# A change to a kernel

A Trainium2 kernel in Tile for eight cores. Each change is traced through the code before it is run; then its result is given, and at the end why.

## The inputs

From the reference program:

~~~python
D_MODEL = 1024
BATCH = 1
SEQ = 512
DEPTH = 2
CHUNK = 64
LEFT_CHUNKS = 8
BAND_CHUNKS = LEFT_CHUNKS + 1
BAND_LEN = BAND_CHUNKS * CHUNK
HEAD_DIM = 64
MIX_A_WIDTH = D_MODEL // 2
MIX_B_WIDTH = D_MODEL - MIX_A_WIDTH
A_HEADS = MIX_A_WIDTH // HEAD_DIM
MAX_REL = 2 * CHUNK
SSM_GROUP = 16
SSM_GROUPS = MIX_B_WIDTH // SSM_GROUP
SSM_STATE = 64
DT_MIN = 1e-3
DT_MAX = 1e-1
C_WIDTH = D_MODEL
C_HEADS = C_WIDTH // HEAD_DIM
SB_BLOCK = 128
D_FF = -(-8 * D_MODEL // (3 * 256)) * 256
DEEPNORM_ALPHA = (2 * DEPTH) ** 0.25
DEEPNORM_BETA = (8 * DEPTH) ** -0.25
LN_EPS = 1e-5
N_EVEN = (DEPTH + 1) // 2
N_ODD = DEPTH // 2
EVEN_IN = 3 * MIX_A_WIDTH + MIX_B_WIDTH
ODD_IN = 3 * C_WIDTH
kernel_name = "hybrid_chunkattn_s5_stickbreak_deepnorm"
~~~

The reference program's inputs, by name, type and shape, before any split over the cores:

~~~text
x: bfloat16 [1, 512, 1024]
even_w_in: bfloat16 [1, 1024, 2048]
even_rel_bias: bfloat16 [1, 8, 257]
ssm_lambda_re: bfloat16 [1, 32, 64]
ssm_lambda_im: bfloat16 [1, 32, 64]
ssm_b_re: bfloat16 [1, 32, 64, 16]
ssm_b_im: bfloat16 [1, 32, 64, 16]
ssm_c_re: bfloat16 [1, 32, 16, 64]
ssm_c_im: bfloat16 [1, 32, 16, 64]
ssm_d: bfloat16 [1, 32, 16]
ssm_log_dt: bfloat16 [1, 32]
ssm_glu_w: bfloat16 [1, 512, 512]
ssm_glu_b: bfloat16 [1, 512]
even_w_out: bfloat16 [1, 1024, 1024]
odd_w_in: bfloat16 [1, 1024, 3072]
odd_w_out: bfloat16 [1, 1024, 1024]
ffn_w1: bfloat16 [2, 1024, 2816]
ffn_w3: bfloat16 [2, 1024, 2816]
ffn_w2: bfloat16 [2, 2816, 1024]
ln_mix_g: bfloat16 [2, 1024]
ln_mix_b: bfloat16 [2, 1024]
ln_ffn_g: bfloat16 [2, 1024]
ln_ffn_b: bfloat16 [2, 1024]
~~~

## The kernel

This version passes the check below.

~~~python
import contextlib
import math
from concourse import mybir
import concourse.bass as bass
BF = mybir.dt.bfloat16
F32 = mybir.dt.float32
AF = mybir.ActivationFunctionType
OP = mybir.AluOpType
AX = mybir.AxisListType
RG = [list(range(8))]
ALPHA = 4 ** 0.25
EPS = 1e-5
TB = 256
NBLK = 2
TO = 32
TWO_PI = 2.0 * math.pi
MAGIC = 12582912.0
def input_shard_spec():
    ax = ("core_a", "core_b", "hbm")
    return {
        "even_rel_bias": (None, ax, None),
        "ssm_lambda_re": (None, ax, None),
        "ssm_lambda_im": (None, ax, None),
        "ssm_b_re": (None, ax, None, None),
        "ssm_b_im": (None, ax, None, None),
        "ssm_c_re": (None, ax, None, None),
        "ssm_c_im": (None, ax, None, None),
        "ssm_d": (None, ax, None),
        "ssm_log_dt": (None, ax),
        "ffn_w1": (None, None, ax),
        "ffn_w3": (None, None, ax),
        "ffn_w2": (None, ax, None),
    }
def kernel(tc, ins, outs):
    nc = tc.nc
    with contextlib.ExitStack() as es:
        _body(tc, nc, ins, outs, es)
def _body(tc, nc, ins, outs, es):
    wp = es.enter_context(tc.sbuf_pool(name="wp", bufs=1))
    ap_ = es.enter_context(tc.sbuf_pool(name="act", bufs=1))
    rp = es.enter_context(tc.sbuf_pool(name="rot", bufs=2))
    pp = es.enter_context(tc.psum_pool(name="ps", bufs=8))
    dp = es.enter_context(tc.tile_pool(name="dram", bufs=1, space=bass.MemoryType.DRAM))
    def W(shape, dt, name, tag=None):
        return wp.tile(shape, dt, name=name, tag=tag or name)
    def A(shape, dt, name):
        return ap_.tile(shape, dt, name=name)
    def R(shape, dt, tag):
        return rp.tile(shape, dt, name=tag, tag=tag)
    def B2(shape, dt, name, tag):
        return ap_.tile(shape, dt, name=name, tag=tag, bufs=2)
    def PS(name="ps"):
        return pp.tile([128, 512], F32, name=name, tag="ps")
    def PSB(name="psb"):
        return pp.tile([128, 1024], BF, name=name, tag="ps")
    pe, ve, ac, gp, sp = nc.tensor, nc.vector, nc.scalar, nc.gpsimd, nc.sync
    ET = mybir.EngineType
    x_t2 = [B2([128, 2, 1024], BF, f"x_tm{i}", "part") for i in range(2)]
    x_tm = [x_t2[i // 2][:, i % 2, :] for i in range(4)]
    win = W([128, 8, 4, 64], BF, "win")
    dtl = W([128, 2, 2], BF, "dtl")
    lam = W([128, 2, 2], BF, "lam")
    bnat = W([128, 2, 3, 16], BF, "bnat")
    cnat = W([64, 2, 2, 64], BF, "cnat")
    ext = dp.tile([1, 512], BF, name="ext")
    dcb = W([64, 1], BF, "dcb")
    dgd = W([64, 64], BF, "dgd")
    tb = W([128, 384], BF, "tb")
    wout0 = W([128, 8, 1024], BF, "wout0")
    glu = W([128, 8, 512], BF, "glu", "sh8b")
    prow = W([128, 128], BF, "prow")
    ident = W([128, 128], BF, "ident")
    jrev = W([128, 128], BF, "jrev")
    ntri = W([128, 128], BF, "ntri")
    nall = W([128, 128], BF, "nall")
    dmask = W([128, 128], BF, "dmask")
    mean_w = W([128, 128], BF, "mean_w")
    NP, NR = 9, 64
    NA = NP + NR
    io2 = W([128, 2, NA], F32, "io2")
    offc = W([128, 2, NA], F32, "offc")
    onez = W([128, 2, 2], F32, "onez")
    hw = W([128, 2, 2, 9, 4, 16], BF, "hw", "sh5")
    gw = W([128, 2, 2, 8, 4, 16], BF, "gw")
    kst = W([128, 8, 64], BF, "kst")
    sh4 = [128, 2, 2, 64]
    rho = A(sh4, F32, "rho")
    xs = A(sh4, BF, "xs")
    xT = W([128, 8, 512], BF, "xT", "sh8a")
    q1 = A([128, 2, 512], BF, "q1")
    k1 = A([128, 512], BF, "k1")
    v1 = A([128, 4, 128], BF, "v1")
    w1, w3, w2 = [], [], []
    L1 = {}
    EXW = dict(c0=TO, h0=8 * TO, f0=8 * TO, h1=8 * TO, c1=TO, h2=8 * TO, f1=8 * TO, h3=8 * TO)
    bufs = {n: [A([128, 8, w], BF, f"{n}{b}") for b in range(NBLK)] for n, w in EXW.items() if n not in ("f1", "h3")}
    bufs["f1"], bufs["h3"] = bufs["f0"], bufs["h0"]
    ccs = {}
    @contextlib.contextmanager
    def exchange(names):
        with tc.collective(replica_groups=RG, sems=2 * len(names),
                           shared_outs=[t[:] for n in names for t in bufs[n]]) as cc:
            for i, n in enumerate(names):
                for b in range(NBLK):
                    ccs[(n, b)] = (cc, cc.sems[2 * i + b])
            yield
    def send(name, b, src, kind):
        dst = bufs[name][b]
        kw = {"a2a": dict(rearrange="R p S f -> S p R f"), "ag": dict(repeat="R p f -> S p R f")}[kind]
        cc, sem = ccs[(name, b)]
        inc = cc.remote_dma_broadcast_einops(dst[:], src, remote_sem=sem, **kw)
        cc.wait_inc(sem, inc, acquire=[dst[:]])
    es.enter_context(exchange(list(EXW)))
    front = tc.manual_schedule(engines={ET.PE, ET.Activation, ET.DVE, ET.Pool, ET.SP})
    front.__enter__()
    sp.dma_start(out=x_t2[0][:], in_=ins["x"][0, 0:256, :].rearrange("(h p) n -> p h n", p=128))
    pid_s = nc.sync.partition_id()
    ac.preload_act_table_set("exp_and_others")
    ld = ins["ssm_log_dt"][0:1, 0:4]
    for ri, nme in enumerate(("ssm_lambda_re", "ssm_lambda_im")):
        ac.dma_start(out=lam[:, ri, :].unsqueeze(2),
                     in_=ins[nme][0].rearrange("(s g) p -> (g p) s", s=2).unsqueeze(2),
                     allow_slow_non_contiguous=True)
    ac.dma_start(out=dtl[:].rearrange("p s g -> p (s g)"), in_=bass.AP(tensor=ld.tensor, offset=ld.offset, ap=[[0, 128], [1, 4]]))
    win_v = ins["even_w_in"][0].rearrange("(k p) n -> p k n", p=128)
    sp.dma_start(out=win[:, :, 3, :], in_=win_v[:, :, bass.ds(pid_s * 64 + 1536, 64)])
    sp.dma_start(out=x_t2[1][:], in_=ins["x"][0, 256:512, :].rearrange("(h p) n -> p h n", p=128))
    for j in range(3):
        sp.dma_start(out=win[:, :, j, :], in_=win_v[:, :, bass.ds(pid_s * 64 + 512 * j, 64)])
    gp.memset(ident[:], 0.0)
    gp.affine_select(out=ident[:], in_=ident[:], compare_op=OP.not_equal, fill=1.0, base=0,
                     pattern=[[-1, 128]], channel_multiplier=1)
    gp.iota(io2[:, :, 0:NP], pattern=[[0, 2], [1, NP]], base=0, channel_multiplier=0, allow_small_or_imprecise_dtypes=True)
    gp.iota(io2[:, :, NP:NA], pattern=[[0, 2], [8, NR]], base=8, channel_multiplier=0, allow_small_or_imprecise_dtypes=True)
    for ri, bn in enumerate(("ssm_b_re", "ssm_b_im")):
        gp.dma_start(out=bnat[:, :, 1 + ri, :], in_=ins[bn][0].rearrange("(s g) p i -> (g p) s i", s=2))
    for ri, cn in enumerate(("ssm_c_im", "ssm_c_re")):
        for dup in range(2):
            gp.dma_start(out=cnat[:, ri, dup, :], in_=ins[cn][0].rearrange("g i p -> (g i) p"))
    rel = ins["even_rel_bias"][0, 0:1, :]
    gp.dma_start(out=ext[0:1, 0:257], in_=rel)
    gp.dma_start(out=ext[0:1, 257:512].unsqueeze(2),
                 in_=bass.AP(tensor=rel.tensor, offset=rel.offset + 256, ap=[[257, 1], [0, 255], [1, 1]]),
                 allow_slow_non_contiguous=True)
    pid_g = nc.gpsimd.partition_id()
    gp.memset(jrev[:], 0.0)
    gp.affine_select(out=jrev[:], in_=jrev[:], compare_op=OP.not_equal, fill=1.0, base=-127,
                     pattern=[[1, 128]], channel_multiplier=1)
    warm = W([128, 512], BF, "warm")
    ve.memset(warm[:], 0.0)
    def warm_pe(n):
        ps = PS("warm_ps")
        for _ in range(n):
            pe.matmul(ps[:, :], lhsT=warm[:, 0:128], rhs=warm[:], start=True, stop=True)
    ve.memset(offc[:, 0, :], 0.25)
    ve.memset(offc[:, 1, :], 0.0)
    ve.memset(onez[:, 0, :], 1.0)
    ve.memset(onez[:, 1, :], 0.0)
    ve.memset(gw[:], 0.0)
    ve.memset(hw[:], 0.0)
    ve.memset(prow[:], 0.0)
    ve.memset(mean_w[:], 1.0 / 1024)
    ve.memset(kst[0:64, 0, :], 0.0)
    ve.memset(xs[:], 0.0)
    ve.memset(rho[:], 0.0)
    dsk = ins["ssm_d"][0].rearrange("g (i o) -> (g i) o", o=1)
    sp.dma_start(out=dcb[:], in_=dsk)
    e0 = ext[0:1, :]
    sp.dma_start(out=tb[:], in_=bass.AP(tensor=e0.tensor, offset=e0.offset + 1, ap=[[1, 128], [1, 384]]))
    for c in range(2):
        sp.dma_start(out=glu[64:128, 4 * c:4 * c + 4, :], in_=ins["ssm_glu_w"][0].rearrange("(r p) n -> p r n", p=64)[:, 4 * c:4 * c + 4, :])
    wo_v = ins["even_w_out"][0].rearrange("(h r p) n -> h p r n", h=2, p=64)
    for c in range(2):
        for h in range(2):
            sp.dma_start(out=wout0[64 * h:64 * h + 64, 4 * c:4 * c + 4, :], in_=wo_v[h, :, 4 * c:4 * c + 4, :])
    for j, nme in enumerate(("ln_mix_g", "ln_mix_b", "ln_ffn_g", "ln_ffn_b")):
        sp.dma_start(out=prow[16 * j:16 * j + 16, :], in_=ins[nme][:, :].rearrange("l (k p) -> (l k) p", p=128))
    sp.dma_start(out=prow[64:68, :], in_=ins["ssm_glu_b"][0:1, :].rearrange("o (r p) -> (o r) p", p=128))
    def gate_dma(t):
        gp.memset(t, 0.0)
    def load_ffn(l):
        a, b, c_ = (W(sh, BF, f"{n}_{l}", tg if l else None) for sh, n, tg in (
            ([128, 8, 352], "w1", "sh8b"), ([128, 8, 352], "w3", "sh5"), ([128, 3, 1024], "w2", "sh8a")))
        if l:
            for t in (a, b, c_):
                gate_dma(t[0:1, 0:2, 0:1])
        for t, n in ((a, "ffn_w1"), (b, "ffn_w3")):
            for c in range(2):
                sp.dma_start(out=t[:, 4 * c:4 * c + 4, :],
                             in_=ins[n][l].rearrange("(k p) n -> p k n", p=128)[:, 4 * c:4 * c + 4, :])
        for k in range(3):
            kk = 128 if k < 2 else 96
            sp.dma_start(out=c_[0:kk, k, :], in_=ins["ffn_w2"][l, 128 * k:128 * k + kk, :])
        w1.append(a); w3.append(b); w2.append(c_)
    def load_mix1(part):
        if part == 0:
            win1 = L1["win"] = W([128, 8, 3, 128], BF, "win1")
            gate_dma(win1[0:1, 0, :, 0:1])
            for j in range(3):
                sp.dma_start(
                    out=win1[:, :, j, :],
                    in_=ins["odd_w_in"][0, :, bass.ds(pid_s * 128 + 1024 * j, 128)].rearrange("(k p) n -> p k n", p=128))
        else:
            wout1 = L1["wout"] = W([128, 8, 1024], BF, "wout1")
            gate_dma(wout1[0:1, :, 0:1])
            for c in range(4):
                sp.dma_start(out=wout1[:, 2 * c:2 * c + 2, :],
                             in_=ins["odd_w_out"][0].rearrange("(r p) n -> p r n", p=128)[:, 2 * c:2 * c + 2, :])
    load_ffn(0)
    dt = W([128, 2], F32, "dt")
    for g2 in range(2):
        ps = slice(64 * g2, 64 * g2 + 64)
        ac.activation(dt[ps, :], dtl[ps, :, g2], AF.Exp)
    ldt = W([128, 2], F32, "ldt")
    th = W([128, 2], F32, "th")
    thn = W([128, 2], F32, "thn")
    ve.scalar_tensor_tensor(th[:], lam[:, 1, :], 1.0 / TWO_PI, dt[:], OP.mult, OP.mult)
    ve.tensor_tensor(ldt[:], lam[:, 0, :], dt[:], OP.mult)
    ve.tensor_scalar(thn[:], th[:], MAGIC, MAGIC, OP.add, OP.subtract)
    mag = W([128, 2, NP], F32, "mag")
    for s in range(2):
        ac.activation(mag[:, s, :], io2[:, 0, 0:NP], AF.Exp, scale=ldt[:, s:s + 1])
    l2 = W([128, 2, 2], F32, "l2")
    ve.tensor_tensor(l2[:], lam[:], lam[:], OP.mult)
    ve.tensor_tensor(th[:], th[:], thn[:], OP.subtract)
    den = W([128, 2], F32, "den")
    ve.tensor_tensor(den[:], l2[:, 0, :], l2[:, 1, :], OP.add)
    ang = W([128, 2, 2, NA], F32, "ang")
    angn = W([128, 2, 2, NA], F32, "angn")
    for s in range(2):
        ve.scalar_tensor_tensor(ang[:, s], io2[:], th[:, s:s + 1], offc[:], OP.mult, OP.add)
    ve.reciprocal(den[:], den[:])
    ve.tensor_scalar(angn[:], ang[:], MAGIC, MAGIC, OP.add, OP.subtract)
    lod = W([128, 3, 2], F32, "lod")
    ve.tensor_tensor(lod[:, 0:2, :], lam[:], den[:].unsqueeze(1).broadcast_to([128, 2, 2]), OP.mult)
    ve.tensor_tensor(ang[:], ang[:], angn[:], OP.subtract)
    tr = W([128, 2, 2, NA], F32, "tr")
    ac.activation(tr[:], ang[:], AF.Sin, scale=6.283184)
    ve.tensor_scalar(lod[:, 2, :], lod[:, 1, :], -1.0, None, OP.mult)
    def x_transpose(i):
        pt = PSB("xt_ps")
        for k in range(8):
            pe.transpose(pt[:, 128 * k:128 * k + 128], x_tm[i][:, 128 * k:128 * k + 128], ident[:])
        return pt[:].rearrange("p (k t) -> p k t", k=8)
    warm_pe(8)
    xt_src = [x_transpose(i) for i in range(2)]
    warm_pe(4)
    ve.tensor_copy(xT[:, :, 0:128], xt_src[0])
    ac.copy(xT[:, :, 128:256], xt_src[1])
    pwr = W([128, 2, 2, NP], F32, "pwr")
    ve.tensor_tensor(pwr[:], tr[:, :, :, 0:NP], mag[:].unsqueeze(2).broadcast_to([128, 2, 2, NP]), OP.mult)
    e1 = W([128, 2, 2], F32, "e1")
    ve.tensor_tensor(e1[:], pwr[:, :, :, 1].rearrange("p s r -> p r s"), onez[:], OP.subtract)
    f1 = W([128, 2, 2], F32, "f1")
    f2 = W([128, 2, 2], F32, "f2")
    ve.tensor_tensor(f1[:], e1[:], lod[:, 0, :].unsqueeze(1).broadcast_to([128, 2, 2]), OP.mult)
    ve.tensor_tensor(f2[:, 0, :], e1[:, 1, :], lod[:, 1, :], OP.mult)
    ve.tensor_tensor(f2[:, 1, :], e1[:, 0, :], lod[:, 2, :], OP.mult)
    ve.tensor_tensor(f1[:], f1[:], f2[:], OP.add)
    xt_src += [x_transpose(2), x_transpose(3)]
    ac.copy(xT[:, :, 256:384], xt_src[2])
    ve.tensor_copy(xT[:, :, 384:512], xt_src[3])
    warm_pe(4)
    ct_ps = PSB("ct_ps")
    for ri in range(2):
        pe.transpose(ct_ps[:, 64 * ri:64 * ri + 64], cnat[:, ri, :, :].rearrange("q d p -> q (d p)"), ident[0:64, 0:64])
    for s in range(2):
        gp.tensor_scalar(rho[:, s, :, 1:64], rho[:, s, :, 1:64], mag[:, s, 8:9], None, OP.add)
    u_ps = PS("u")
    xv = xT[:].rearrange("p k (c a j) -> p k j a c", a=4, j=2)
    for j in range(2):
        for k in range(8):
            pe.matmul(u_ps[64 * (1 - j):64 * (1 - j) + 64, 0:256], lhsT=win[:, k, 3, :], rhs=xv[:, k, j],
                      start=(k == 0), stop=(k == 7))
    cT = W([128, 2, 3, 16], F32, "cT")
    for s in range(2):
        for g2 in range(2):
            ac.copy(cT[64 * g2:64 * g2 + 64, s, 0:2, :],
                           ct_ps[64 * g2:64 * g2 + 64, 0:128].rearrange("p (r g i) -> p r g i", r=2, g=4)[:, :, 2 * s + g2, :])
    shb = [128, 2, 2, 16]
    fb = [f1[:, ri, :].unsqueeze(2).unsqueeze(3).broadcast_to(shb) for ri in range(2)]
    b1 = W(shb, F32, "b1")
    b2 = W(shb, F32, "b2")
    bb = W([128, 2, 3, 16], F32, "bb")
    ve.tensor_scalar(bnat[:, :, 0, :], bnat[:, :, 2, :], -1.0, None, OP.mult)
    ve.tensor_tensor(b1[:], bnat[:, :, 1:3, :], fb[0], OP.mult)
    ve.tensor_tensor(b2[:], bnat[:, :, 0:2, :], fb[1], OP.mult)
    ve.tensor_tensor(bb[:, :, 0:2, :], b1[:], b2[:], OP.add)
    ve.tensor_scalar(bb[:, :, 2, :], bb[:, :, 0, :], -1.0, None, OP.mult)
    def powers(eng, dst, first, second, n, s, tag, eng0=None):
        sh = [128, 2, n, 16]
        t = []
        for v, ri in ((first, 0), (second, 1)):
            o = rp.tile(sh, F32, name="pw", tag=f"pw_{tag}{ri}{s}", bufs=1)
            (eng0 or eng if ri == 0 else eng).tensor_tensor(o[:], v.unsqueeze(2).broadcast_to(sh),
                              pwr[:, s, ri, 0:n].unsqueeze(1).unsqueeze(3).broadcast_to(sh), OP.mult)
            t.append(o)
        for g2 in range(2):
            ps = slice(64 * g2, 64 * g2 + 64)
            eng.tensor_tensor(dst[ps, s, :, :, 2 * s + g2, :], t[0][ps], t[1][ps], OP.subtract)
    gp.tensor_tensor(dgd[:], ident[0:64, 0:64], dcb[:].broadcast_to([64, 64]), OP.mult)
    gp.tensor_scalar(cT[:, :, 2, :], cT[:, :, 0, :], -1.0, None, OP.mult)
    hv1 = (cT[:, 1, 1:3, :], cT[:, 1, 0:2, :])
    for s in range(2):
        powers(ve, gw, bb[:, s, 0:2, :], bb[:, s, 1:3, :], 8, s, "g")
    powers(gp, hw, cT[:, 0, 1:3, :], cT[:, 0, 0:2, :], 9, 0, "h")
    gp.memset(tb[0:64, 0:64], -1e30)
    powers(gp, hw, *hv1, 9, 1, "h", ve)
    uT = A([128, 4, 64], BF, "uT")
    ac.copy(uT[:], u_ps[:, 0:256].rearrange("p (a c) -> p a c", a=4))
    gT = W([128, 4, 4, 128], BF, "gT")
    s_ps = PS("s_ps")
    def g_transpose(sr):
        gt_ps = PSB("gt_ps")
        for a in range(4):
            pe.transpose(gt_ps[:, 128 * a:128 * a + 128],
                         gw[:, sr // 2, sr % 2, 6 - 2 * a:8 - 2 * a].rearrange("p k g i -> p (k g i)"), ident[:])
        (ve.tensor_copy if sr % 2 else ac.copy)(gT[:, sr], gt_ps[:, 0:512].rearrange("p (a n) -> p a n", a=4))
    def s_mm(sr):
        for a in range(4):
            pe.matmul(s_ps[:, 64 * sr:64 * sr + 64], lhsT=gT[:, sr, a, :], rhs=uT[:, a, :], start=(a == 0), stop=(a == 3))
    qk_ps = PS("qk")
    for k in range(8):
        pe.matmul(qk_ps[:, :], lhsT=win[:, k, 0:2, :], rhs=xT[:, k, :], start=(k == 0), stop=(k == 7))
    qT = A([64, 512], BF, "qT")
    kT = A([64, 512], BF, "kT")
    for sr in range(4):
        g_transpose(sr)
    ac.mul(qT[:], qk_ps[0:64, :], 0.125)
    ac.copy(kT[:], qk_ps[64:128, :])
    ac.preload_act_table_set("exp_and_others")
    for sr in range(4):
        s_mm(sr)
    cat0 = [A([128, 8, TO], BF, f"cat0_{b}") for b in range(NBLK)]
    at = [dict() for _ in range(4)]
    def scores(i):
        nk = 128 * (i + 1)
        s_ = at[i]["s"] = PS("s0")
        for kt in range(i + 1):
            d = min(i - kt, 2)
            pe.matmul(s_[:, 128 * kt:128 * kt + 128], lhsT=tb[:, 128 * d:128 * d + 128], rhs=jrev[:],
                      start=(kt == 0), stop=False, skip_group_check=True)
        pe.matmul(s_[:, 0:nk], lhsT=qT[:, 128 * i:128 * i + 128], rhs=kT[:, 0:nk], start=False, stop=True,
                  skip_group_check=True)
    def maxes(i):
        nm = at[i]["nm"] = R([128, 1], F32, "nm")
        ve.tensor_reduce(nm[:], at[i]["s"][:, 0:128 * (i + 1)], AX.X, OP.max, negate=True)
    def exps(i):
        nk = 128 * (i + 1)
        p_ = at[i]["p"] = R([128, 512], BF, "p0")
        ssum = at[i]["sum"] = R([128, 1], F32, "ssum")
        ac.activation(p_[:, 0:nk], at[i]["s"][:, 0:nk], AF.Exp, bias=at[i]["nm"][:], accum_out=ssum[:])
    def norm(i):
        ssum = at[i]["sum"]
        ve.reciprocal(ssum[:], ssum[:])
        dg = at[i]["dg"] = R([128, 128], BF, "dg")
        ve.tensor_scalar(dg[:], ident[:], ssum[:], None, OP.mult)
    def p_trans(i, eng):
        nk = 128 * (i + 1)
        pt = PS("pt")
        for kt in range(i + 1):
            pe.matmul(pt[:, 128 * kt:128 * kt + 128], lhsT=at[i]["p"][:, 128 * kt:128 * kt + 128], rhs=at[i]["dg"][:],
                      start=True, stop=True)
        pT = at[i]["pT"] = R([128, 512], BF, "pT")
        if eng is ac:
            ac.copy(pT[:, 0:nk], pt[:, 0:nk])
        else:
            ve.tensor_copy(pT[:, 0:256], pt[:, 0:256])
            ac.copy(pT[:, 256:nk], pt[:, 256:nk])
    def att_out(i, eng):
        o_ = PS("o0")
        for kt in range(i + 1):
            pe.matmul(o_[0:64, 0:128], lhsT=v0[:, kt, :], rhs=at[i]["pT"][:, 128 * kt:128 * kt + 128], start=(kt == 0), stop=(kt == i))
        dst = cat0[i // 2][0:64].rearrange("p s t -> p (s t)")[:, 128 * (i % 2):128 * (i % 2) + 128]
        (ac.copy if eng is ac else eng.tensor_copy)(dst, o_[0:64, 0:128])
    res = []
    K = {}
    I32 = mybir.dt.int32
    def ln_start(r):
        rb = R([128, 2, 8 * TO], BF, "ln_rb")
        rf = r[:].rearrange("p k t -> p (k t)")
        ac.activation(rb[:, 1, :], rf, AF.Square)
        ve.tensor_copy(rb[:, 0, :], rf)
        return rb
    def layernorm(r, rb, g, bt, name):
        st = PS("st")
        for k in range(8):
            pe.matmul(st[:, 0:2 * TO].rearrange("p (w t) -> p w t", w=2), lhsT=mean_w[:],
                      rhs=rb[:, :, TO * k:TO * k + TO], start=(k == 0), stop=(k == 7))
        sh = [128, 8, TO]
        mean, ex2 = st[:, 0:TO], st[:, TO:2 * TO]
        nv = R([128, TO], F32, "ln_nv")
        y = R([128, TO], F32, "ln_y")
        t = R([128, TO], F32, "ln_t")
        mc = R([128, TO], F32, "ln_mc")
        ve.tensor_copy(mc[:], mean)
        ve.tensor_tensor(nv[:], mc[:], mean, OP.mult)
        gp.tensor_tensor(r[:], r[:], mc[:].unsqueeze(1).broadcast_to(sh), OP.subtract)
        gp.tensor_tensor(r[:], r[:], g, OP.mult)
        ve.scalar_tensor_tensor(nv[:], ex2, EPS, nv[:], OP.add, OP.subtract)
        ve.tensor_scalar(nv[:], nv[:], EPS, None, OP.max)
        ve.tensor_scalar(y[:].bitcast(I32), nv[:].bitcast(I32), -0.5, 0x5f3759df, OP.mult, OP.add)
        ve.tensor_tensor(t[:], y[:], y[:], OP.mult)
        ve.tensor_tensor(t[:], t[:], nv[:], OP.mult)
        ve.scalar_tensor_tensor(t[:], t[:], 10.0 / 3.0, t[:], OP.subtract, OP.mult)
        ve.scalar_tensor_tensor(y[:], t[:], 5.0, y[:], OP.add, OP.mult)
        ve.scalar_tensor_tensor(r[:], r[:], 0.375, y[:].unsqueeze(1).broadcast_to(sh), OP.mult, OP.mult)
        h = A(sh, BF, name)
        ve.tensor_tensor(h[:], r[:], bt, OP.add)
        return h
    def residual(b, ps):
        r = R([128, 8, TO], F32, "ln_r")
        ve.scalar_tensor_tensor(r[:].rearrange("p k t -> p (k t)"), res[b][:].rearrange("p k t -> p (k t)"), ALPHA,
                                ps[:, 0:8 * TO], OP.mult, OP.add)
        return r
    def out_proj(lay, b):
        cat = bufs["c0" if lay == 0 else "c1"][b]
        wo = wout0 if lay == 0 else L1["wout"]
        if lay == 0:
            z_ps = PS("z_ps")
            for rr in range(4):
                for k in range(8):
                    pe.matmul(z_ps[:, TO * rr:TO * rr + TO], lhsT=glu[64:128, k, 128 * rr:128 * rr + 128],
                              rhs=cat[64:128, k, :], start=(k == 0), stop=(k == 7))
            z = R([128, 4, TO], F32, "glu_z")
            hi = slice(64, 128)
            ve.tensor_tensor(z[:], z_ps[:, 0:4 * TO].rearrange("p (r t) -> p r t", r=4),
                             K["glub2"][:].unsqueeze(2).broadcast_to([128, 4, TO]), OP.add)
            yield
            zt = R([128, 8, TO], BF, "glu_zt")
            for e in range(2):
                ac.activation(zt[hi].rearrange("p (r e) t -> p e r t", e=2)[:, e], z[64 * e:64 * e + 64], AF.Tanh, scale=0.25)
            ve.tensor_scalar(zt[hi], zt[hi], 0.25, 0.25, OP.mult, OP.add)
            ve.tensor_tensor(cat[hi], cat[hi], zt[hi], OP.mult)
            yield
        m_ps = PS("m_ps")
        for m in range(8):
            for k in range(8):
                pe.matmul(m_ps[:, TO * m:TO * m + TO], lhsT=wo[:, k, 128 * m:128 * m + 128], rhs=cat[:, k, :],
                          start=(k == 0), stop=(k == 7))
            if m == 3:
                yield
        r = residual(b, m_ps)
        rb = ln_start(r)
        yield
        h = layernorm(r, rb, gcol(0, lay), gcol(1, lay), f"hm{lay}_{b}")
        res[b] = h
        send("h0" if lay == 0 else "h2", b, h[:].rearrange("p k t -> p (k t)"), "ag")
        yield
    def ffn(lay, b):
        hT = bufs["h0" if lay == 0 else "h2"][b][:].rearrange("p r (k t) -> p k r t", k=8)
        g = B2([128, 3, TB], BF, f"g{lay}_{b}", "g")
        for m in range(3):
            mm = 128 if m < 2 else 96
            ps = PS("gu")
            for half, w in ((0, w1[lay]), (1, w3[lay])):
                for k in range(8):
                    pe.matmul(ps[0:mm, TB * half:TB * half + TB].rearrange("p (r t) -> p r t", r=8),
                              lhsT=w[:, k, 128 * m:128 * m + mm], rhs=hT[:, k], start=(k == 0), stop=(k == 7))
                if half == 0:
                    yield
            sl = R([128, TB], F32, "silu")
            ac.activation(sl[0:mm], ps[0:mm, 0:TB], AF.Silu)
            ve.tensor_tensor(g[0:mm, m, :], sl[0:mm], ps[0:mm, TB:2 * TB], OP.mult)
            yield
        part = B2([128, 8, 8, TO], BF, f"part{lay}_{b}", "part")
        for mp in range(4):
            ps = PS("w2")
            for h_ in range(2):
                m = 2 * mp + h_
                for k in range(3):
                    kk = 128 if k < 2 else 96
                    pe.matmul(ps[:, TB * h_:TB * h_ + TB], lhsT=w2[lay][0:kk, k, 128 * m:128 * m + 128], rhs=g[0:kk, k, :],
                              start=(k == 0), stop=(k == 2))
            ac.copy(
                part[:, :, 2 * mp:2 * mp + 2, :].rearrange("p s k t -> p k s t"),
                ps[:, :].rearrange("p (k s t) -> p k s t", k=2, s=8))
            if mp == 3:
                send(f"f{lay}", b, part[:].rearrange("p s k t -> p s (k t)"), "a2a")
            yield
    def ffn_ln(lay, b):
        rc = bufs[f"f{lay}"][b]
        ps = PS("rs")
        for k in range(8):
            pe.matmul(ps[:, 0:8 * TO], lhsT=ident[:], rhs=rc[:, k, :], start=(k == 0), stop=(k == 7))
        r = residual(b, ps)
        rb = ln_start(r)
        yield
        h = layernorm(r, rb, gcol(2, lay), gcol(3, lay), f"hf{lay}_{b}")
        res[b] = h
        if lay == 0:
            send("h1", b, h[:].rearrange("p k t -> p (k t)"), "ag")
            yield
            return
        yield
        pt = PSB("ht")
        for k in range(8):
            q = k // 2
            pe.transpose(pt[32 * q:32 * q + 32, 128 * (k % 2):128 * (k % 2) + 128], h[:, k, :], ident[:])
        o = R([128, 256], BF, "o_fin")
        ac.copy(o[:], pt[:, 0:256])
        send("h3", b, o[:], "ag")
        hv = bufs["h3"][b]
        for q in range(4):
            (sp if q % 2 else ac).dma_start(
                out=outs[0][0, TB * b:TB * b + TB, 256 * q:256 * q + 256].rearrange("(r t) n -> t r n", t=TO),
                in_=hv[32 * q:32 * q + 32, :, :])
        yield
    scores(0)
    scores(1)
    k_ps = PS("k_ps")
    k0_ps = PS("k0_ps")
    gf = lambda sr, n: gw[:, sr // 2, sr % 2, 0:n].rearrange("p k g i -> p (k g i)")
    hf = lambda sr, n: hw[:, sr // 2, sr % 2, 0:n].rearrange("p m g i -> p (m g i)")
    for sr in range(4):
        pe.matmul(k_ps[:, 0:448], lhsT=gf(sr, 2), rhs=hf(sr, 7), start=(sr == 0), stop=False, skip_group_check=True)
    pe.matmul(k_ps[0:64, 0:64], lhsT=ident[0:64, 0:64], rhs=dgd[:], start=False, stop=True, skip_group_check=True)
    for sr in range(4):
        pe.matmul(k0_ps[64:128, 0:64], lhsT=gf(sr, 1), rhs=hf(sr, 1), start=(sr == 0), stop=False, skip_group_check=True)
    pe.matmul(k0_ps[64:128, 0:64], lhsT=ident[0:64, 0:64], rhs=dgd[:], start=False, stop=True, skip_group_check=True)
    v_ps = PS("v")
    for i in range(4):
        for k in range(8):
            pe.matmul(v_ps[:, 64 * i:64 * i + 64], lhsT=xT[:, k, 128 * i:128 * i + 128], rhs=win[:, k, 2, :],
                      start=(k == 0), stop=(k == 7))
    sv = s_ps[:, 0:256].rearrange("p (s r c) -> p s r c", s=2, r=2)
    cs = [tr[:, :, w_, NP:NA].unsqueeze(2).broadcast_to(sh4) for w_ in range(2)]
    r1 = A(sh4, F32, "r1")
    r2 = A(sh4, F32, "r2")
    vv = A(sh4, F32, "vv")
    ww = A(sh4, F32, "ww")
    ve.tensor_tensor(r1[:], sv, cs[0], OP.mult)
    ve.tensor_tensor(r2[:], sv, cs[1], OP.mult)
    ve.tensor_tensor(vv[:, :, 0, :], r1[:, :, 0, :], r2[:, :, 1, :], OP.add)
    ve.tensor_tensor(vv[:, :, 1, :], r1[:, :, 1, :], r2[:, :, 0, :], OP.subtract)
    ve.tensor_tensor_scan(ww[:].rearrange("p s r c -> p (s r c)"), rho[:].rearrange("p s r c -> p (s r c)"),
                          vv[:].rearrange("p s r c -> p (s r c)"), 0.0, OP.mult, OP.add)
    maxes(0)
    ve.tensor_tensor(r1[:], ww[:], cs[0], OP.mult)
    ve.tensor_tensor(r2[:], ww[:], cs[1], OP.mult)
    maxes(1)
    exps(0)
    ac.copy(kst[:, 1:8, :], k_ps[:, 0:448].rearrange("p (m n) -> p m n", m=7))
    ac.copy(kst[64:128, 0, :], k0_ps[64:128, 0:64])
    exps(1)
    v0 = A([128, 4, 64], BF, "v0")
    ac.copy(v0[:], v_ps[:, 0:256].rearrange("p (i d) -> p i d", i=4))
    for b in range(NBLK):
        t = A([128, 8, TO], BF, f"xown{b}")
        gp.tensor_copy(t[:], xT[:, :, bass.ds(pid_g * TO + b * TB, TO)])
        res.append(t)
    ve.tensor_tensor(xs[:, :, 0, 1:64], r1[:, :, 0, 0:63], r2[:, :, 1, 0:63], OP.subtract)
    ve.tensor_tensor(xs[:, :, 1, 1:64], r1[:, :, 1, 0:63], r2[:, :, 0, 0:63], OP.add)
    norm(0)
    norm(1)
    y_ps = PS("y_ps")
    for b in range(4):
        mm = [(kst[:, 2 * (b - a):2 * (b - a) + 2, :], uT[:, a, :]) for a in range(b + 1)]
        mm += [(hw[:, s, ri, 2 * b + 1:2 * b + 3], xs[:, s, ri, :]) for s in range(2) for ri in range(2)]
        for n, (l_, r_) in enumerate(mm):
            l_ = l_.rearrange("p m n -> p (m n)") if len(l_.shape) == 3 else l_.rearrange("p m g i -> p (m g i)")
            pe.matmul(y_ps[:, 64 * b:64 * b + 64], lhsT=l_, rhs=r_, start=(n == 0), stop=(n == len(mm) - 1))
    def gate(blk):
        cv = cat0[blk][64:128].rearrange("p s t -> p (s t)").rearrange("p (c a j) -> p j a c", a=4, j=2)
        for j in range(2):
            ps = slice(64 * j, 64 * j + 64)
            src_t = yt[ps, :].rearrange("p (a c) -> p a c", a=4)[:, :, 32 * blk:32 * blk + 32]
            src_y = y_ps[ps, 0:256].rearrange("p (a c) -> p a c", a=4)[:, :, 32 * blk:32 * blk + 32]
            ve.scalar_tensor_tensor(cv[:, j], src_t, 1.0, src_y, OP.add, OP.mult)
    y2 = A([128, 256], F32, "y2")
    ac.activation(y2[:], y_ps[:, 0:256], AF.Square)
    p_trans(0, ac)
    p_trans(1, ac)
    scores(2)
    scores(3)
    ve.tensor_scalar(y2[:], y2[:], 0.044715, 1.0, OP.mult, OP.add)
    ve.tensor_tensor(y2[:], y2[:], y_ps[:, 0:256], OP.mult)
    maxes(2)
    yt = A([128, 256], F32, "yt")
    ac.activation(yt[:], y2[:], AF.Tanh, scale=math.sqrt(2 / math.pi))
    att_out(0, ac)
    att_out(1, ac)
    gate(0)
    send("c0", 0, cat0[0][:], "a2a")
    exps(2)
    maxes(3)
    exps(3)
    gate(1)
    norm(2)
    norm(3)
    p_trans(2, ac)
    p_trans(3, None)
    pc_ps = PSB("pc_ps")
    pe.transpose(pc_ps[:, 0:128], prow[:], ident[:])
    pcol = W([128, 128], F32, "pcol")
    ve.tensor_copy(pcol[:], pc_ps[:, 0:128])
    K["pcol"] = pcol
    gcol = lambda j, l: pcol[:, 16 * j + 8 * l:16 * j + 8 * l + 8].unsqueeze(2).broadcast_to([128, 8, TO])
    glub2 = K["glub2"] = W([128, 4], F32, "glub2")
    ve.tensor_scalar(glub2[:], pcol[:, 64:68], 2.0, None, OP.mult)
    att_out(2, ac)
    oA = out_proj(0, 0)
    next(oA)
    att_out(3, ve)
    next(oA)
    send("c0", 1, cat0[1][:], "a2a")
    load_mix1(0)
    gp.memset(q1[:], 0.0)
    gp.memset(ntri[:], 0.0)
    gp.affine_select(out=ntri[:], in_=ntri[:], compare_op=OP.is_ge, fill=-1.0, base=0,
                     pattern=[[1, 128]], channel_multiplier=-1)
    gp.memset(nall[:], -1.0)
    gp.memset(dmask[:], 0.0)
    gp.affine_select(out=dmask[:], in_=dmask[:], compare_op=OP.is_gt, fill=-1e30, base=0,
                     pattern=[[1, 128]], channel_multiplier=-1)
    def mixer1(b):
        win1 = L1["win"]
        hb = bufs["h1"][b][:].rearrange("p r (k t) -> p k r t", k=8)
        ps = PS("qk1")
        for j in range(2):
            for k in range(8):
                pe.matmul(ps[:, TB * j:TB * j + TB].rearrange("p (r t) -> p r t", r=8), lhsT=win1[:, k, j, :], rhs=hb[:, k],
                          start=(k == 0), stop=(k == 7))
        for h in range(2):
            pr = slice(64 * h, 64 * h + 64)
            ac.mul(q1[pr, h, TB * b:TB * b + TB], ps[pr, 0:TB], 0.125)
        ve.tensor_copy(k1[:, TB * b:TB * b + TB], ps[:, TB:2 * TB])
        yield
        ps = PS("v1")
        for k in range(8):
            pe.matmul(ps[:, 0:TB].rearrange("p (r t) -> p r t", r=8), lhsT=win1[:, k, 2, :], rhs=hb[:, k],
                      start=(k == 0), stop=(k == 7))
        vT = R([128, TB], BF, "vT")
        ac.copy(vT[:], ps[:, 0:TB])
        yield
        q0 = 2 * b
        kts = list(range(q0 + 1, -1, -1))
        zt, spb, w = {}, {}, {}
        for kt in kts:
            lo = 128 if kt == q0 + 1 else 0
            n = TB - lo
            z = PS("z1")
            zv = z[:, 0:2 * n].rearrange("p (h q) -> p h q", h=2)
            for h in range(2):
                pe.matmul(zv[:, h, :], lhsT=k1[:, 128 * kt:128 * kt + 128], rhs=q1[:, h, TB * b + lo:TB * b + TB],
                          start=(h == 0), stop=False, skip_group_check=True)
            if kt >= q0:
                for h in range(2):
                    pe.matmul(zv[:, h, 0:128], lhsT=ident[:], rhs=dmask[:], start=False, stop=False, skip_group_check=True)
            spf = rp.tile([128, 2 * n], F32, name="spf", tag=f"spf{kt}", bufs=1)
            ac.activation(spf[:], z[:, 0:2 * n], AF.Softplus)
            sb = rp.tile([128, 2, n], BF, name="spb", tag=f"spb{kt}", bufs=1)
            ve.tensor_copy(sb[:].rearrange("p h q -> p (h q)"), spf[:])
            zt[kt] = (z, zv, spf, n, lo)
            spb[kt] = (sb, lo)
        pv = PSB("pv")
        for i in range(2):
            pe.transpose(pv[:, 128 * i:128 * i + 128], vT[:, 128 * i:128 * i + 128], ident[:])
        ve.tensor_copy(v1[:, 2 * b:2 * b + 2, :], pv[:, 0:256].rearrange("p (i d) -> p i d", i=2))
        yield
        for kt in kts:
            z, zv, spf, n, lo = zt[kt]
            for h in range(2):
                for kk in range(q0 + 1, kt - 1, -1):
                    src, slo = spb[kk]
                    off = slo - lo
                    pe.matmul(zv[:, h, off:n], lhsT=(ntri if kk == kt else nall)[:], rhs=src[:, h, :],
                              start=False, stop=(kk == kt), skip_group_check=True)
            ve.tensor_tensor(spf[:], z[:, 0:2 * n], spf[:], OP.subtract)
            wt = rp.tile([128, 2, n], BF, name="wt", tag=f"wt{kt}", bufs=1)
            ac.activation(wt[:].rearrange("p h q -> p (h q)"), spf[:], AF.Exp)
            w[kt] = (wt, lo)
        yield
        o_ps = PS("o1")
        order = list(range(q0 + 2))
        for kt in order:
            wt, lo = w[kt]
            for h in range(2):
                pe.matmul(o_ps[64 * h:64 * h + 64, lo:TB], lhsT=v1[:, kt, 64 * h:64 * h + 64], rhs=wt[:, h, :],
                          start=(kt == 0), stop=(kt == order[-1]), skip_group_check=True)
        cat = A([128, 8, TO], BF, f"cat1_{b}")
        ac.copy(cat[:].rearrange("p s t -> p (s t)"), o_ps[:, 0:TB])
        send("c1", b, cat[:], "a2a")
        yield
    def run(plan, **gens):
        for step in plan.split():
            name, _, n = step.partition("*")
            for _ in range(int(n or 1)):
                next(gens[name])
    front.__exit__(None, None, None)
    order = tc.manual_schedule(engines={ET.PE, ET.SP, ET.Pool})
    with order:
        oB = out_proj(0, 1)
        fA, fB = ffn(0, 0), ffn(0, 1)
        run("oA*2 oB*2 oA oB*3", oA=oA, oB=oB)
        load_mix1(1)
        run("fA*10", fA=fA)
        load_ffn(1)
        lA, lB = ffn_ln(0, 0), ffn_ln(0, 1)
        run("fB*3 lA fB*2 lA fB*5", fB=fB, lA=lA)
        mA, mB = mixer1(0), mixer1(1)
        run("mA lB mA lB mA*3", mA=mA, lB=lB)
        oA, oB = out_proj(1, 0), out_proj(1, 1)
        fA, fB = ffn(1, 0), ffn(1, 1)
        run("mB*3 oA*3 mB*2 fA*3 oB*2 fA*2 oB fA*5", oA=oA, mB=mB, oB=oB, fA=fA, fB=fB)
        lA, lB = ffn_ln(1, 0), ffn_ln(1, 1)
        run("fB*3 lA fB*2 lA fB*5 lA lB*3", fB=fB, lA=lA, lB=lB)
~~~

## The check

Each version is built for the chip and then run in the instruction-level simulator with its race detector on. The run must end, and the outputs must be finite and agree with the reference within bounds. A version can fail by a data race, a semaphore race, a deadlock, NaN or inf, wrong values, a read of memory that it has not written, or a refusal by the build. The simulator fills memory that was never written with NaN and refuses most reads of bytes that still belong to an earlier tile. Tile gives a tile its slot at its first write; tiles of one tag take their slots in the order in which the code first writes them, while other ready work may be reordered; a deadlock over slots is found when the kernel is built.

## Change 1, to the kernel above

~~~diff
--- before.py
+++ after.py
@@ -72,6 +72,7 @@
     ident = W([128, 128], BF, "ident")
     jrev = W([128, 128], BF, "jrev")
     ntri = W([128, 128], BF, "ntri")
+    nid = W([128, 128], BF, "nid")
     nall = W([128, 128], BF, "nall")
     dmask = W([128, 128], BF, "dmask")
     mean_w = W([128, 128], BF, "mean_w")
@@ -607,7 +608,8 @@
     load_mix1(0)
     gp.memset(q1[:], 0.0)
     gp.memset(ntri[:], 0.0)
-    gp.affine_select(out=ntri[:], in_=ntri[:], compare_op=OP.is_ge, fill=-1.0, base=0,
+    gp.tensor_scalar(nid[:], ident[:], -1.0, None, OP.mult)
+    gp.affine_select(out=ntri[:], in_=ntri[:], compare_op=OP.is_gt, fill=-1.0, base=0,
                      pattern=[[1, 128]], channel_multiplier=-1)
     gp.memset(nall[:], -1.0)
     gp.memset(dmask[:], 0.0)
@@ -649,26 +651,28 @@
                     pe.matmul(zv[:, h, 0:128], lhsT=ident[:], rhs=dmask[:], start=False, stop=False, skip_group_check=True)
             spf = rp.tile([128, 2 * n], F32, name="spf", tag=f"spf{kt}", bufs=1)
             ac.activation(spf[:], z[:, 0:2 * n], AF.Softplus)
-            sb = rp.tile([128, 2, n], BF, name="spb", tag=f"spb{kt}", bufs=1)
-            ve.tensor_copy(sb[:].rearrange("p h q -> p (h q)"), spf[:])
-            zt[kt] = (z, zv, spf, n, lo)
-            spb[kt] = (sb, lo)
+            hl = rp.tile([128, 2, 2, n], BF, name="hl", tag=f"hl{kt}", bufs=1)
+            hf_, lf_ = (hl[:, w_].rearrange("p h q -> p (h q)") for w_ in range(2))
+            ve.tensor_copy(hf_, spf[:])
+            ve.tensor_tensor(lf_, spf[:], hf_, OP.subtract)
+            zt[kt] = (z, zv, n, lo)
+            spb[kt] = (hl, lo)
         pv = PSB("pv")
         for i in range(2):
             pe.transpose(pv[:, 128 * i:128 * i + 128], vT[:, 128 * i:128 * i + 128], ident[:])
         ve.tensor_copy(v1[:, 2 * b:2 * b + 2, :], pv[:, 0:256].rearrange("p (i d) -> p i d", i=2))
         yield
         for kt in kts:
-            z, zv, spf, n, lo = zt[kt]
+            z, zv, n, lo = zt[kt]
             for h in range(2):
                 for kk in range(q0 + 1, kt - 1, -1):
                     src, slo = spb[kk]
                     off = slo - lo
-                    pe.matmul(zv[:, h, off:n], lhsT=(ntri if kk == kt else nall)[:], rhs=src[:, h, :],
-                              start=False, stop=(kk == kt), skip_group_check=True)
-            ve.tensor_tensor(spf[:], z[:, 0:2 * n], spf[:], OP.subtract)
+                    pe.matmul(zv[:, h, off:n], lhsT=(ntri if kk == kt else nall)[:], rhs=src[:, 0, h, :],
+                              start=False, stop=False, skip_group_check=True)
+                pe.matmul(zv[:, h, :], lhsT=nid[:], rhs=spb[kt][0][:, 1, h, :], start=False, stop=True, skip_group_check=True)
             wt = rp.tile([128, 2, n], BF, name="wt", tag=f"wt{kt}", bufs=1)
-            ac.activation(wt[:].rearrange("p h q -> p (h q)"), spf[:], AF.Exp)
+            ac.activation(wt[:].rearrange("p h q -> p (h q)"), z[:, 0:2 * n], AF.Exp)
             w[kt] = (wt, lo)
         yield
         o_ps = PS("o1")
~~~

### Trace

**Step 1. The hunks.**
- Hunk 1 adds `nid`, a [128, 128] bf16 tile in pool `wp`, under its own tag.
- Hunk 2 fills `nid` on GpSimd from `ident` times -1.0, and changes the compare of `ntri` from `is_ge` to `is_gt`.
- Hunk 3, first loop of `mixer1`: tags `spb{kt}` go and tags `hl{kt}` come, of shape [128, 2, 2, n]. Two VectorE ops fill each tile, and the tuple in `zt` loses `spf`.
- Hunk 3, second loop: the rhs becomes `src[:, 0, h, :]`, one `nid` matmul per head is added, the VectorE subtract goes, and `Exp` reads PSUM `z` directly.

**Step 2. Is `nid` written before it is read?** `gp.tensor_scalar(nid[:], ident[:], -1.0, None, OP.mult)` writes all 128×128 elements. `ident` was filled by the first `memset` and `affine_select` on GpSimd, far earlier. The Trainium skill's GPSIMD page warns that successive Pool instructions are no barrier between Q7 cores. Here input and output name the same partitions, so each core reads its own 16, and Tile also tracks the dependency. The matmul reads `nid` only in `mixer1`. This closes.

**Step 3. Does the new triangle keep the sum right?** `pattern=[[1, 128]], channel_multiplier=-1` gives the value j - p.
- Before, `is_ge` kept 0 for j ≥ p and put -1 for j < p. As lhsT, output row m received minus the sum over k > m.
- Now the diagonal j = p also holds -1, so row m receives minus the sum of the high parts over k ≥ m.
- The `nid` matmul adds minus the low part of row m.
- With hi = bf16(spf) and lo = bf16(spf - hi), hi + lo reproduces spf to roughly 16 bits.

The removed `OP.subtract` of `spf` is therefore replaced exactly once. Other rows used the rounded bf16 value before and still do.

**Step 4. Trips of the two loops.**
- For b = 0, `kts` = [1, 0]. At kt = 1, lo = 128 and n = 128. The only kk is 1, off = 0, and the `ntri` matmul writes `zv[:, h, 0:128]` from 128 columns. `nid` then writes 128 columns.
- At kt = 0, n = 256. kk = 1 has slo = 128, so off = 128 and `zv[:, h, 128:256]` takes 128 columns through `nall`. kk = 0 has off = 0 and 256 columns, and `nid` writes 256 columns.
- For b = 1, `kts` = [3, 2, 1, 0]. The middle trip kt = 2 takes kk = 3 at off 128 and kk = 2 at off 0. The last trip kt = 0 takes kk = 3 to 0, then `nid`.

All shapes agree, and the largest output is 2·256 fp32 = one 2 KiB bank.

**Step 5. Accumulation bits.** Only the h = 0 matmul on `k1` has `start=True`. It clears the bank's bits, the h = 1 columns are overwritten by their first write, and later matmuls add. The PSUM page says `last_mm` has no effect on hardware, and that a synchronised read in the middle of a group is allowed. So the Softplus read followed by more matmuls is sound. The new `nid` matmul has `start=False` and adds.

**Step 6. Masked entries.** `dmask` puts -1e30 into z, Softplus gives 0, and hi = lo = 0. Exp of about -1e30 is 0. No inf - inf arises, because spf is finite.

**Step 7. Are the new operands legal?** `ve.tensor_tensor(lf_, spf[:], hf_, OP.subtract)` takes two SBUF inputs, both starting at partition 0, so the rule on differing quadrants is not touched. Its output is bf16 in SBUF and it is not a reduction. `hl[:, w_]` is [128, 2, n] and flattens contiguously. ScalarE may read fp32 PSUM. `hf_` does not replace the lambda `hf`.

**Step 8. Slots and order.** `hl{kt}` has one slot. The plan runs `mA*3` to its end before `mB*3`, so PE's reads of the b = 0 tiles precede, in program order, the first writes for b = 1. `spf` is now released after the VectorE subtract, earlier than before. `z` is released after `Exp`; at most four of the eight banks are z tiles in one `mixer1`. No new cycle is seen.

**Step 9. Does SBUF still hold everything?** Sum in bytes per partition, each slot rounded up to 32 B, before the change.
- `wp`: `win` to `tb` 5792; `wout0` 16384; `sh8b` 8192; seven 128×128 constants 1792; `io2`, `offc`, `onez` 1248; `sh5` 5632 (set by `w3_1`); `gw` 4096; `kst` 1024; `sh8a` 8192; `warm` 1024; layer-0 FFN weights 17408; `win1` 6144; `wout1` 16384. `dt`, `ldt`, `th`, `thn`, `den`, `mag`, `l2` are 288; `ang`, `angn`, `tr` 3552; `lod`, `pwr`, `e1`, `f1`, `f2` 288; `cT`, `b1`, `b2`, `bb` 1280; `gT` 4096; `pcol`, `glub2` 544. Total 103360.
- `act`: `part` 8192; `rho`, `xs`, `q1`, `k1`, `v1` 5632; exchange buffers 34816; `uT`, `qT`, `kT` 2560; `cat0` 1024; `r1` to `ww` 4096; `v0` 512; `xown` 1024; `y2`, `yt` 2048; `hm` and `hf` 4096; `g` 3072; `cat1` 1024. Total 68096.
- `rot`: `pw` tags 8704; `nm`, `ssum` 128; `p0`, `dg`, `pT` 4608; `ln_rb` 2048; four small `ln` tags 1024; `ln_r` 2048; `glu_z`, `glu_zt`, `silu`, `o_fin`, `vT` 6144; `spf` 7168; `spb` 3584; `wt` 3584. Total 38016.

Sum: 209472. The skill's SBUF page gives 224 KiB active less 16 KiB of DMA scratch, about 208 KiB = 212992. The slack is 3520.

**Step 10. Growth against the slack.** `spb` held 1024·3 + 512 = 3584. `hl` holds 2048·3 + 1024 = 7168, so it adds 3584. `nid` adds 256. Growth is 3840, and the new sum is 213312, which is 320 bytes over.

Could a smaller slot size hide this? Without the 32-byte rounding the total falls by about 550 to about 212760, which fits barely. With the rounding it does not fit. The three pools stay open to the end through `es`, so no tag gives its space to another pool. `spf` keeps its four tags, so its shorter life returns nothing.

**Step 11. Weighing.** The arithmetic, shapes, accumulation and ordering hold. The one fault found is space: a sum 320 bytes above the stated limit, met at the build ahead of any run. The margin is small and the limit is given as approximate, so doubt remains. The forecast is a refusal by the build for lack of SBUF; if the pools fit after all, the version should pass.

Verdict before the run: the build refuses it (chance of passing: 35 in 100).

### Result

The version was refused by the build.

~~~text
ValueError: Not enough space for pool "rot" with 41.625 kb per partition, max_allocated=0 in MemoryType.SB. There was 40.15625 kb per partition left
Pool allocated at kernel.py:49
~~~

## Trying a fix

Steps 9 to 11 found it. The message's pool "rot" asks 41.625 KiB (42624 bytes) against 40.15625 KiB left (41120), 1504 bytes over where step 10 counted 320. At least 1504 bytes must go; `spf`, now dead after the low-part subtract, needs no slot per `kt`.

~~~diff
--- before.py
+++ after.py
@@ -650,5 +650,5 @@
                 for h in range(2):
                     pe.matmul(zv[:, h, 0:128], lhsT=ident[:], rhs=dmask[:], start=False, stop=False, skip_group_check=True)
-            spf = rp.tile([128, 2 * n], F32, name="spf", tag=f"spf{kt}", bufs=1)
+            spf = R([128, 2 * n], F32, "spf")
             ac.activation(spf[:], z[:, 0:2 * n], AF.Softplus)
             hl = rp.tile([128, 2, 2, n], BF, name="hl", tag=f"hl{kt}", bufs=1)
~~~

The four `spf{kt}` slots took 7168 bytes; one tag with two slots of 2048 takes 4096, so 3072 bytes return against 1504 missing. A third `Softplus` now waits for two VectorE reads that depend on no later instruction, so no slot cycle is seen. The count missed 1184 bytes before, but the message's own numbers set the shortfall. What remains is the untested arithmetic of hi and lo, which steps 3 to 6 support. Chance of passing: 90 in 100.

The patched version passed the check.

The run confirms that sharing two `spf` slots makes the pools fit and that the changed arithmetic passes the bounds; the patched version was not run on a chip. The patch cures the fault for the check. It keeps the whole change and gives up only slack in order: a `Softplus` can no longer run ahead of VectorE's two reads of the `spf` filled two `Softplus` ops before.

## Why change 1 failed

The build lays out each pool with one slot set per tag, sized to its largest tile, so the four `hl{kt}` tags together cost twice the four `spb{kt}` tags. Before the change the lines fitted with 2336 bytes to spare, against a growth of 3840. There `spf` lived on to the second loop's subtract and the `Exp` that read its result, so two slots could not have served four trips; now its last read is in its own trip.

On a chip. The build refuses this version, so no program exists and nothing reaches a chip.

The trace in hindsight. The forecast was right. Step 10 decided it: `hl` adds 3584, `nid` 256, growth 3840; those numbers recount.

Step 9's "The slack is 3520" is false: the message implies 2336. The printed tiles of `wp` and `act` do sum to the trace's totals, but those of `rot` sum to 39040, not 38016, which is why the message puts `rot` 1024 above its 41600 for the changed version; the message also puts the room left 160 below its 41280, and no printed line accounts for that. By the build's count, step 9's total of 38016 for `rot` is therefore 1024 too low, and its sum of 209472 and step 10's 213312 carry that error.

Step 10's "320 bytes over", repeated in step 11, is therefore really 1504. Its "which fits barely" is false too: dropping about 550 bytes of rounding would still leave some 954 missing.

The result settles the doubt in step 11: the pools do not fit. The patched version, which keeps the triangle, `nid` and the split, bears out steps 3 to 8 for the check.

To carry over. When a change widens a tile that has one tag per loop index, sum the growth over all the tags and add it to the pool sums; then look for a neighbouring tag whose tile now dies earlier and can share slots.
